# A change to a kernel

A Trainium2 kernel in Tile for eight cores. Each change is traced through the code before it is run; then its result is given, and at the end why.

## The inputs

From the reference program:

~~~python
D_MODEL = 2048
BATCH = 1
SEQ = 512
DEPTH = 1
HEAD_DIM = 128
N_HEADS = D_MODEL // HEAD_DIM
N_FOX_HEADS = N_HEADS // 2
N_NSA_HEADS = N_HEADS - N_FOX_HEADS
NSA_GROUP = 4
NSA_KV_HEADS = N_NSA_HEADS // NSA_GROUP
D_MIX = (N_FOX_HEADS + N_NSA_HEADS) * HEAD_DIM
CMP_BLOCK = 32
CMP_STRIDE = 16
SLC_BLOCK = 64
SLC_TOPK = 16
WINDOW = 512
Q_BLOCK = 128
D_FF = -(-8 * D_MODEL // (3 * 256)) * 256
RMS_EPS = 1e-6
NEG_INF = -1e30
FORCE_SCORE = 1e9
FOX_W = N_FOX_HEADS * HEAD_DIM
NSA_W = N_NSA_HEADS * HEAD_DIM
KV_W = NSA_KV_HEADS * HEAD_DIM
IN_SPLITS = (FOX_W, FOX_W, FOX_W, N_FOX_HEADS, NSA_W, KV_W, KV_W, KV_W, KV_W, KV_W, KV_W, 3 * N_NSA_HEADS)
IN_WIDTH = sum(IN_SPLITS)
kernel_name = "hybrid_fox_nsa_parallel_heads"
_drawn_inputs = setup_float32
def setup_float32(seed: int = 0) -> dict:
    key = jax.random.key(0)
    ks = jax.random.split(key, 20)
    f32 = jnp.float32
    nrm = lambda k, shape, s: jax.random.normal(k, shape, f32) * s
    gain = lambda k, shape: 1.0 + 0.02 * jax.random.normal(k, shape, f32)
    L = DEPTH
    return {
        "x": nrm(ks[0], (BATCH, SEQ, D_MODEL), 1.0),
        "attn_norm": gain(ks[1], (L, D_MODEL)),
        "w_in": nrm(ks[2], (L, D_MODEL, IN_WIDTH), D_MODEL ** -0.5),
        "fox_forget_bias": 3.0 + 0.5 * jax.random.normal(ks[3], (L, N_FOX_HEADS), f32),
        "fox_q_norm": gain(ks[4], (L, HEAD_DIM)),
        "fox_k_norm": gain(ks[5], (L, HEAD_DIM)),
        "nsa_q_norm": gain(ks[6], (L, HEAD_DIM)),
        "cmp_k_norm": gain(ks[7], (L, HEAD_DIM)),
        "slc_k_norm": gain(ks[8], (L, HEAD_DIM)),
        "win_k_norm": gain(ks[9], (L, HEAD_DIM)),
        "cmp_pos_k": nrm(ks[10], (L, CMP_BLOCK, HEAD_DIM), 0.02),
        "cmp_pos_v": nrm(ks[11], (L, CMP_BLOCK, HEAD_DIM), 0.02),
        "cmp_w_k": nrm(ks[12], (L, CMP_BLOCK, HEAD_DIM, HEAD_DIM), (CMP_BLOCK * HEAD_DIM) ** -0.5),
        "cmp_w_v": nrm(ks[13], (L, CMP_BLOCK, HEAD_DIM, HEAD_DIM), (CMP_BLOCK * HEAD_DIM) ** -0.5),
        "w_out": nrm(ks[14], (L, D_MIX, D_MODEL), D_MIX ** -0.5),
        "ffn_norm": gain(ks[15], (L, D_MODEL)),
        "w_gate": nrm(ks[16], (L, D_MODEL, D_FF), D_MODEL ** -0.5),
        "w_up": nrm(ks[17], (L, D_MODEL, D_FF), D_MODEL ** -0.5),
        "w_down": nrm(ks[18], (L, D_FF, D_MODEL), D_FF ** -0.5),
    }
def setup_float32(seed=0):
    import zlib
    import numpy as np
    out = dict(_drawn_inputs(seed))
    spreads = {}
    factors = {'attn_norm': 4.775,
     'fox_q_norm': 8.0,
     'fox_k_norm': 8.0,
     'nsa_q_norm': 8.0,
     'cmp_k_norm': 8.0,
     'slc_k_norm': 8.0,
     'win_k_norm': 8.0,
     'cmp_pos_k': 31.684,
     'cmp_pos_v': 25.34,
     'ffn_norm': 3.953}
    for name, (base, spread) in spreads.items():
        noise = np.random.default_rng([zlib.crc32(name.encode()), seed]).standard_normal(out[name].shape)
        drawn = base * np.exp(spread * noise) if base else spread * noise
        out[name] = __import__('jax').numpy.asarray(drawn.astype(out[name].dtype))
    for name, factor in factors.items():
        out[name] = (out[name] * factor).astype(out[name].dtype)
    return out
def setup_inputs():
    return {k: jnp.asarray(v).astype(jnp.bfloat16) for k, v in setup_float32(0).items()}
~~~

## The kernel

This version passes the check below. Parts that the changes do not touch are left out, as marked.

~~~python
import numpy as np
import concourse.bass as bass
from concourse import mybir
BF = mybir.dt.bfloat16
F32 = mybir.dt.float32
F16 = mybir.dt.float16
I32 = mybir.dt.int32
ACT = mybir.ActivationFunctionType
ALU = mybir.AluOpType
AX = mybir.AxisListType
G8 = [list(range(8))]
NEG = -1e30
EPS = 1e-6
SC = 128.0 ** -0.5
NT = 4
# ... lines 16 to 27 left out
def kernel(tc, ins, outs):
# ... lines 29 to 43 left out
    with (
        tc.sbuf_pool(name="cst", bufs=1) as cst,
        tc.sbuf_pool(name="wts", bufs=1) as wts,
        tc.sbuf_pool(name="act", bufs=1) as actp,
        tc.sbuf_pool(name="wk", bufs=2) as wk,
        tc.psum_pool(name="ps_mm", bufs=3) as ps_mm,
        tc.psum_pool(name="ps_s", bufs=2) as ps_s,
        tc.psum_pool(name="ps_t", bufs=2) as ps_t,
        tc.psum_pool(name="ps_o", bufs=1) as ps_o,
    ):
        nc.scalar.preload_act_table_set("natural_log_exp_and_others")
        ld = nc.sync.dma_start
        vec = cst.tile([128, 128], BF, name="vec")
        vec2 = cst.tile([128, 128], BF, name="vec2")
        xb = [actp.tile([128, 2048], BF, name=f"xb{t}", tag=f"xb{t}") for t in range(NT)]
        win = {n: wts.tile([128, 16, c], BF, name="win_" + n, tag="win_" + n) for n, c in
               (("kv", 128), ("kh", 68), ("qn", 128), ("kf", 128), ("qf", 128), ("vf", 128))}
        wout = wts.tile([128, 16, 256], BF, name="wout")
        wg = [wts.tile([128, 4, 704], BF, name=f"wg{i}") for i in range(4)]
        wx = wts.tile([128, 16, 128], BF, name="wx")
        wc = wts.tile([128, 2, 4, 128], BF, name="wc")
        xown = actp.tile([128, NT, 256], BF, name="xown")
        tab = cst.tile([128, 8], F32, name="tab")
        slope = tab[:, 0:1]
        fbias = cst.tile([128, 1], BF, name="fbias")
        nc.vector.memset(vec[:], 0.0)
        nc.vector.memset(vec2[:], 0.0)
        ld(out=vec[0:16, :], in_=ins["attn_norm"][0].rearrange("(k p) -> k p", p=128))
        def wpiece(name, c0, off, n, k0=0, k1=16):
            with nc.allow_non_contiguous_dma(reason="narrow gate columns"):
                return ld(out=win[name][:, k0:k1, c0:c0 + n], in_=w_in[:, k0:k1, bass.ds(off, n)])
        lds = []
        def load_x(t):
            lds.append(ld(out=xb[t][:], in_=x_d[t * 128:(t + 1) * 128, :]))
        for t in range(NT):
            load_x(t)
        for k0 in (0, 8):
            lds.append(wpiece("kv", 0, pid * 128 + (pid + 2) // 8 * 256 + 4104, 128, k0, k0 + 8))
        ld(out=tab[:], in_=tab_d[bass.ds(pid, 1), :].partition_broadcast(128))
        for i, n in enumerate(["fox_q_norm", "fox_k_norm", "nsa_q_norm", "cmp_k_norm", "slc_k_norm", "win_k_norm"]):
            ld(out=vec2[16 + i:17 + i, :], in_=ins[n][0:1, :])
        ld(out=vec2[22:24, :], in_=ins["ffn_norm"][0].rearrange("(k p) -> k p", p=128)[bass.ds(pid * 2, 2), :])
        ld(out=vec2[32:36, :], in_=ins["cmp_pos_k"][0])
        ld(out=vec2[36:40, :], in_=ins["cmp_pos_v"][0])
        lds.append(wpiece("kh", 0, pid * 64 + pid // 4 * 256 + 4872, 64))
        wpiece("kh", 64, pid + 3072, 1)
        wpiece("kh", 65, pid * 3 + 5640, 3)
        ld(out=fbias[:], in_=ins["fox_forget_bias"][0:1, bass.ds(pid, 1)].partition_broadcast(128))
        for k0 in (0, 8):
            lds.append(wpiece("qn", 0, pid * 128 + 3080, 128, k0, k0 + 8))
# ... lines 94 to 99 stand in the diff
        lds.append(ld(out=wout[:, 0:8], in_=ins["w_out"][0].rearrange("(k p) c -> p k c", p=128)[:, 0:8]))
        lds.append(ld(out=wout[:, 8:16], in_=ins["w_out"][0].rearrange("(k p) c -> p k c", p=128)[:, 8:16]))
        lds.append(ld(out=xown[:], in_=x_d.rearrange("(t p) c -> p t c", p=128)[:, :, bass.ds(pid * 256, 256)]))
# ... lines 103 to 115 stand in the diff
                wdn.append(actp.tile([128, 2048], BF, name=f"wdn{k}", tag=WD[k]))
            else:
                wdn.append(wts.tile([128, 2048], BF, name=f"wdn{k}", tag="win_" + WD[k]))
            lds.append(ld(out=wdn[k][0:n_, :], in_=ins["w_down"][0][k * 128:k * 128 + n_, :]))
        def chain_loads():
            for a, b in zip(lds[3:], lds):
                tc.add_manual_dep(a.ins, b.ins.name, mybir.DependencyInfo(mybir.DependencyClass.Sync, mybir.DependencyReason.DATA),
                                  reason="few loads in flight")
        ones = cst.tile([128, 128], F32, name="ones")
        nc.vector.memset(ones[:], 1.0)
        zero = cst.tile([128, 128], F32, name="zero")
        nc.vector.memset(zero[:], 0.0)
        identf = cst.tile([128, 128], F32, name="identf")
        nc.gpsimd.affine_select(out=identf[:], in_=ones[:], compare_op=ALU.is_equal, fill=0.0, base=0,
                                pattern=[[-1, 128]], channel_multiplier=1)
        ident = cst.tile([128, 128], BF, name="ident")
        nc.vector.tensor_copy(ident[:], identf[:])
        ident16 = cst.tile([128, 128], F16, name="ident16")
        nc.vector.tensor_copy(ident16[:], identf[:])
        epst = cst.tile([128, 1], F32, name="epst")
        nc.vector.memset(epst[:], EPS)
        ones_bf = cst.tile([128, 128], BF, name="ones_bf")
        nc.vector.memset(ones_bf[:], 1.0)
# ... lines 139 to 142 left out
        def exchange(dst, src, repeat=None, rearrange=None):
            with tc.collective(replica_groups=G8, shared_outs=[dst], sems=1) as cc:
                (recv,) = cc.sems
                inc = cc.remote_dma_broadcast_einops(dst, src, remote_sem=recv, repeat=repeat, rearrange=rearrange)
                cc.wait_inc(recv, inc, acquire=[dst])
        def rstd(dst, ms_in, scale):
            p, n = dst.shape[0], dst.shape[-1]
            tmp = wk.tile([128, 32], F32, name="rs_tmp")
            nc.scalar.activation(tmp[0:p, 0:n], ms_in, ACT.Ln, bias=epst[0:p], scale=scale)
            nc.scalar.activation(dst, tmp[0:p, 0:n], ACT.Exp, scale=-0.5)
        gT = cst.tile([128, 128], F32, name="gT")
        def gains(v, c0, c1):
            gps = ps_t.tile([128, 1024], BF, name="tp")
            nc.tensor.transpose(gps[:, 0:128], v[:], ident[:])
            nc.vector.tensor_copy(gT[:, c0:c1], gps[:, c0:c1])
        xT = [actp.tile([128, 16, 128], F16, name=f"xT{t}", tag=f"xT{t}") for t in range(NT)]
        hxs = {}
        def stats(t):
            hxs[t] = wk.tile([128, 2048], F16, name="hx", tag="hx")
            ssx = wk.tile([128, 2], F32, name="ssx")
            nc.scalar.activation(hxs[t][:], xb[t][:], ACT.Square, accum_out=ssx[:, 0:1])
# ... lines 164 to 166 left out
        def scale(t, rx):
            nc.vector.tensor_scalar(out=hxs[t][:], in0=xb[t][:], scalar1=rx[:], scalar2=None, op0=ALU.mult)
        def xpose(t, i):
            tp = ps_t.tile([128, 1024], F16, name="tp")
# ... lines 171 to 174 left out
        def xevac(t, i, tp, act=False):
# ... lines 176 to 178 left out
            else:
                nc.vector.tensor_tensor(out=xT[t][:, i * 8:i * 8 + 8, :], in0=tp[:].rearrange("p (a b) -> p a b", a=8),
                                        in1=gT[:, i * 8:i * 8 + 8].unsqueeze(2).to_broadcast([128, 8, 128]), op=ALU.mult)
        hT = {n: actp.tile([128, 512], F16, name=n + "T") for n in ("qf", "kf", "qn", "ks", "kw")}
        vf = actp.tile([128, NT, 128], F16, name="vf")
        vnsa = actp.tile([128, NT, 2, 128], F16, name="vnsa")
        kvp = actp.tile([128, 512], F16, name="kvp")
        kvall = actp.tile([128, 8, 512], F16, name="kvall")
        khp = actp.tile([128, NT, 64], F16, name="khp")
        khall = actp.tile([128, 8, NT, 64], F16, name="khall", tag="khall")
        fb = actp.tile([128, 512], F32, name="fb")
        z = actp.tile([128, NT, 4], F32, name="z")
        gates = actp.tile([128, NT, 3], F32, name="gates")
        kcT = actp.tile([128, 32], F16, name="kcT")
        vcT = actp.tile([128, 128], F16, name="vcT")
        nc.vector.memset(vcT[:], 0.0)
        vc = actp.tile([128, 128], F16, name="vc")
        pc = actp.tile([128, NT, 128], F16, name="pc")
        nc.vector.memset(pc[:], 0.0)
        oT = [actp.tile([128, 2, 128], F16, name=f"oT{t}") for t in range(NT)]
        x1 = [actp.tile([128, 256], F32, name=f"x1_{t}") for t in range(NT)]
        pay = [actp.tile([128, 258], BF, name=f"pay{t}") for t in range(NT)]
        fin = [actp.tile([128, 256], BF, name=f"fin{t}") for t in range(NT)]
        oall, x1all = {}, {}
        ut = cst.tile([128, 128], F32, name="ut")
        nc.gpsimd.affine_select(out=ut[:], in_=ones[:], compare_op=ALU.is_ge, fill=0.0, base=0,
                                pattern=[[1, 128]], channel_multiplier=-1)
        trib = cst.tile([128, 128], BF, name="trib")
        nc.gpsimd.affine_select(out=trib[:], in_=zero[:], compare_op=ALU.is_ge, fill=NEG, base=0,
                                pattern=[[-1, 128]], channel_multiplier=1)
        kpos = cst.tile([128, 512], F32, name="kpos")
        nc.gpsimd.iota(kpos[:], pattern=[[1, 512]], base=0, channel_multiplier=0, allow_small_or_imprecise_dtypes=True)
        abias = cst.tile([128, 512], F32, name="abias")
        cb0 = cst.tile([128, 32], F32, name="cb0")
        cbias = cst.tile([128, NT, 32], F32, name="cbias")
        gqk = cst.tile([128, 3], F32, name="gqk")
        gkv = cst.tile([128, 3], F32, name="gkv")
        def late_consts():
            gains(vec2, 16, 40)
            nc.vector.tensor_copy(gqk[:], gT[:, 16:19])
            nc.vector.tensor_scalar(out=gqk[:, 0:1], in0=gT[:, 16:17], scalar1=SC, scalar2=None, op0=ALU.mult)
            nc.vector.tensor_scalar(out=gqk[:, 2:3], in0=gT[:, 18:19], scalar1=SC, scalar2=None, op0=ALU.mult)
            nc.vector.scalar_tensor_tensor(out=gkv[:, 0:1], in0=gT[:, 20:21], scalar=tab[:, 1:2], in1=tab[:, 3:4], op0=ALU.mult, op1=ALU.add)
            nc.vector.scalar_tensor_tensor(out=gkv[:, 1:2], in0=gT[:, 21:22], scalar=tab[:, 2:3], in1=gkv[:, 0:1], op0=ALU.mult, op1=ALU.add)
        def bias_consts():
            nc.vector.tensor_scalar(out=abias[:], in0=kpos[:], scalar1=slope, scalar2=None, op0=ALU.mult)
            nc.gpsimd.affine_select(out=abias[:, 384:512], in_=abias[:, 384:512], compare_op=ALU.is_ge, fill=NEG, base=0,
                                    pattern=[[-1, 128]], channel_multiplier=1)
            nc.vector.tensor_scalar(out=cb0[:], in0=kpos[:, 0:32], scalar1=slope, scalar2=16.0, op0=ALU.mult, op1=ALU.mult)
# ... lines 228 to 251 stand in the diff
            nc.vector.tensor_copy(kh[:], ps[0:68, :])
            tp = ps_s.tile([128, 512], F32, name="s")
            for t in range(NT):
                nc.tensor.transpose(tp[:, t * 68:(t + 1) * 68], kh[:, t * 128:(t + 1) * 128], identf[0:68, 0:68])
            tv = tp[:, 0:272].rearrange("p (t c) -> p t c", t=NT)
# ... lines 257 to 269 stand in the diff
            nc.scalar.activation(y[:, 1, :], y[:, 0, :], ACT.Abs)
            nc.scalar.activation(y[:, 2, :], y[:, 1, :], ACT.Exp, scale=-1.0)
            nc.scalar.activation(y[:, 3, :], y[:, 2, :], ACT.Ln, bias=onec[:])
            lf = wk.tile([128, NT], F32, name="lf")
            nc.vector.scalar_tensor_tensor(out=lf[:], in0=y[:, 0, :], scalar=0.0, in1=y[:, 3, :], op0=ALU.min, op1=ALU.subtract)
            cps = ps_s.tile([128, 512], F32, name="s")
            for t in range(NT):
                lfb = wk.tile([128, 128], F32, name="lfb")
                nc.vector.tensor_scalar(out=lfb[:], in0=ones[:], scalar1=lf[:, t:t + 1], scalar2=-1.0, op0=ALU.mult, op1=ALU.mult)
                nc.tensor.matmul(cps[:, t * 128:(t + 1) * 128], lhsT=lfb[:], rhs=ut[:], start=True, stop=True)
            nc.vector.tensor_copy(fb[:, 0:128], cps[:, 0:128])
            for t in range(1, NT):
                nc.vector.tensor_scalar(out=fb[:, t * 128:(t + 1) * 128], in0=cps[:, t * 128:(t + 1) * 128],
                                        scalar1=fb[:, t * 128 - 1:t * 128], scalar2=None, op0=ALU.add)
            ge = wk.tile([128, NT, 3], F32, name="ge")
            nc.scalar.activation(ge[:], z[:, :, 1:4], ACT.Exp, scale=-1.0)
            nc.vector.tensor_scalar(out=ge[:], in0=ge[:], scalar1=1.0, scalar2=None, op0=ALU.add)
            nc.vector.reciprocal(gates[:], ge[:])
        def kv_prep():
            kv = kvall[:].rearrange("p (j g) f -> p j g f", g=2)
            nc.vector.tensor_copy(hT["ks"][:], kv[:, 2, bass.ds(grp_v, 1), :].rearrange("p o f -> p (o f)"))
            nc.scalar.copy(hT["kw"][:], kv[:, 3, bass.ds(grp_a, 1), :].rearrange("p o f -> p (o f)"))
        def v_prep():
            kh = khall[:].rearrange("p (i g h) t d -> p i g h t d", i=2, g=2)
            for i in range(2):
                nc.vector.tensor_copy(vnsa[:, :, i, :].rearrange("p t (h d) -> p h t d", h=2),
                                      kh[:, i, bass.ds(grp_v, 1)].rearrange("p o h t d -> p (o h) t d"))
        def compress():
            sel = actp.tile([128, 2, 4, 2, 31], F16, name="sel")
            kflat = kvall[:].rearrange("p r f -> p (r f)")
            cps = ps_o.tile([128, 512], F32, name="o")
            cpay = actp.tile([128, 2, 62], F32, name="cpay")
            for j in range(2):
                for g in range(2):
                    nc.vector.tensor_tensor(out=sel[:, j, :, g, :].rearrange("p i n -> p n i"), in0=kflat[:, bass.ds(pid_v * 4 + 512 * (2 * j + g), 496)].rearrange("p (n s) -> p n s", s=16)[:, :, 0:4],
                                            in1=gT[:, 32 + 4 * j:36 + 4 * j].unsqueeze(1).to_broadcast([128, 31, 4]), op=ALU.add)
# ... lines 306 to 312 left out
        def compress_send(cpay):
            exchange(call[:], cpay[:], repeat="R p j n -> S p R j n")
        def compress_norm():
            raw = wk.tile([128, 2, 31], F32, name="craw", bufs=1)
            cv = call[:].rearrange("p r j (g n) -> p j g n r", g=2)
            for j in range(2):
                nc.vector.reduce_sum(raw[:, j, :], cv[:, j, bass.ds(grp_v, 1), :, :].rearrange("p o n r -> p (o n) r"), axis=AX.X)
            sq = wk.tile([128, 31], F32, name="csq", bufs=1)
            nc.vector.tensor_tensor(out=sq[:], in0=raw[:, 0, :], in1=raw[:, 0, :], op=ALU.mult)
            mp = ps_o.tile([128, 512], F32, name="o")
            nc.tensor.matmul(mp[:, 0:31], lhsT=ones[:], rhs=sq[:], start=True, stop=True)
            cr = wk.tile([128, 31], F32, name="crs", bufs=1)
            rstd(cr[:], mp[:, 0:31], 1.0 / 128)
            nc.vector.scalar_tensor_tensor(out=kcT[:, 0:31], in0=raw[:, 0, :], scalar=gT[:, 19:20], in1=cr[:], op0=ALU.mult, op1=ALU.mult)
            nc.vector.tensor_copy(vcT[:, 0:31], raw[:, 1, :])
            tp = ps_t.tile([128, 1024], F16, name="tp")
            nc.tensor.transpose(tp[:, 0:128], vcT[:], ident16[:])
            nc.scalar.copy(vc[:], tp[:, 0:128])
        pTs = {}
        um = {}
        def unit_s(b, t):
            L = 128 * (t + 1)
            qn, kn = {"f": ("qf", "kf"), "s": ("qn", "ks"), "w": ("qn", "kw")}[b]
            S = ps_s.tile([128, 512], F32, name="s")
            nc.tensor.matmul(S[:, 0:L], lhsT=hT[qn][:, t * 128:(t + 1) * 128], rhs=hT[kn][:, 0:L], start=True, stop=(b != "f"))
            if b == "f":
                nc.tensor.matmul(S[:, L - 128:L], lhsT=ident[:], rhs=trib[:], start=False, stop=True)
            bias = fb[:, 0:L] if b == "f" else abias[:, 512 - L:512]
            tb = wk.tile([128, 512], F32, name="sm_t", tag="f32s", bufs=3)
            nm = wk.tile([128, 4], F32, name="sm_n", bufs=4)
            nc.vector.tensor_tensor_reduce(out=tb[:, 0:L], in0=S[:, 0:L], in1=bias, scale=-1.0, scalar=3e38,
                                           op0=ALU.add, op1=ALU.min, accum_out=nm[:, 0:1])
            pe = wk.tile([128, 512], F16, name="sm_p", tag="sm_p", bufs=3)
            nc.scalar.activation(pe[:, 0:L], tb[:, 0:L], ACT.Exp, bias=nm[:, 0:1], scale=-1.0, accum_out=nm[:, 1:2])
            um[b, t] = (nm, pe)
        def unit_p(b, t):
            L = 128 * (t + 1)
            nm, pe = um.pop((b, t))
            nc.vector.reciprocal(nm[:, 2:3], nm[:, 1:2])
            p = wk.tile([128, 512], F16, name="p_hat", tag="p_hat", bufs=3)
            if b == "f":
                nc.vector.tensor_scalar(out=p[:, 0:L], in0=pe[:, 0:L], scalar1=nm[:, 2:3], scalar2=None, op0=ALU.mult)
            else:
                gi = 1 if b == "s" else 2
                nc.vector.tensor_scalar(out=p[:, 0:L], in0=pe[:, 0:L], scalar1=nm[:, 2:3], scalar2=gates[:, t, gi:gi + 1],
                                        op0=ALU.mult, op1=ALU.mult)
            um[b, t] = p
        def unit_t(b, t):
            transposed(um.pop((b, t)), t + 1, (b, t), 0 if b == "s" else 1)
        def transposed(p, nb, key, eng):
            tp = ps_t.tile([128, 1024], F16, name="tp")
            for j in range(nb):
                nc.tensor.transpose(tp[:, j * 128:(j + 1) * 128], p[:, j * 128:(j + 1) * 128], ident16[:])
            pT = actp.tile([128, nb * 128], F16, name="pT_%s_%d" % key)
            if eng == 0:
                nc.vector.tensor_copy(pT[:], tp[:, 0:nb * 128])
# ... lines 369 to 406 stand in the diff
            wp = ps_s.tile([128, 512], F32, name="s")
            n = 0
            for b in range(2):
                for rr in range(8):
                    nc.tensor.matmul(wp[:, 0:256], lhsT=oall[t][:, rr, b, :], rhs=wout[:, b * 8 + rr, :], start=(n == 0), stop=(n == 15))
                    n += 1
            nc.vector.tensor_tensor(out=x1[t][:], in0=wp[:, 0:256], in1=xown[:, t, :], op=ALU.add)
            sq = wk.tile([128, 256], BF, name="sq1")
            st = wk.tile([128, 1], F32, name="st1")
            nc.scalar.activation(sq[:], x1[t][:], ACT.Square, accum_out=st[:])
            nc.vector.tensor_copy(pay[t][:, 256:258].bitcast(F32), st[:])
            xbs[t] = wk.tile([128, 256], BF, name="x1b")
            nc.vector.tensor_copy(xbs[t][:], x1[t][:])
        xbs = {}
        def stage_Wt(t):
            xb = xbs[t]
            tp = ps_t.tile([128, 1024], BF, name="tp")
            for i in range(2):
                nc.tensor.transpose(tp[:, i * 128:(i + 1) * 128], xb[:, i * 128:(i + 1) * 128], ident[:])
            nc.vector.tensor_tensor(out=pay[t][:, 0:256].rearrange("p (a b) -> p a b", a=2),
                                    in0=tp[:, 0:256].rearrange("p (a b) -> p a b", a=2),
                                    in1=gT[:, 22:24].unsqueeze(2).to_broadcast([128, 2, 128]), op=ALU.mult)
            x1all[t] = actp.tile([128, 8, 258], BF, name=f"x1all{t}", tag=f"xb{t}")
            exchange(x1all[t][:].bitcast(I32), pay[t][:].bitcast(I32), repeat="R p f -> S p R f")
        r2s = {}
        def pre(t):
            ms = wk.tile([128, 2], F32, name="ms1")
            st = wk.tile([128, 8], F32, name="st8")
            nc.gpsimd.tensor_copy(st[:], x1all[t][:, :, 256:258].bitcast(F32).rearrange("p r o -> p (r o)"))
            for h in (4, 2, 1):
                nc.gpsimd.tensor_tensor(out=st[:, 0:h], in0=st[:, 0:h], in1=st[:, h:2 * h], op=ALU.add)
            nc.gpsimd.tensor_scalar(out=ms[:, 0:1], in0=st[:, 0:1], scalar1=1.0 / 2048, scalar2=EPS, op0=ALU.mult, op1=ALU.add)
            nc.gpsimd.tensor_tensor(out=ms[:, 1:2], in0=ms[:, 0:1], in1=mhalf[:], op=ALU.pow)
            rb = wk.tile([128, 128], F32, name="rb")
            nc.vector.tensor_scalar(out=rb[:], in0=ones[:], scalar1=ms[:, 1:2], scalar2=None, op0=ALU.mult)
            r2s[t] = rb
        def stage_GU(t, mid=None):
            def mts(ps, w, nm):
                for m in range(nm):
                    for k in range(16):
                        nc.tensor.matmul(ps[:, m * 128:(m + 1) * 128], lhsT=w(k)[:, m * 128:(m + 1) * 128],
                                         rhs=x1all[t][:, k // 2, (k % 2) * 128:(k % 2 + 1) * 128], start=(k == 0), stop=(k == 15))
            hh = wk.tile([128, 6, 128], BF, name="hh")
            pg = mm_tile()
            mts(pg, lambda k: wg[k // 4][:, k % 4, 0:512], 4)
            rp = ps_s.tile([128, 512], F32, name="s")
            nc.tensor.matmul(rp[:, 0:128], lhsT=r2s[t][:], rhs=identf[:], start=True, stop=True)
            r2 = wk.tile([128, 128], F32, name="r2")
            nc.vector.tensor_copy(r2[:], rp[:, 0:128])
            pu = mm_tile()
            mts(pu, lambda k: wu[k // 4][:, k % 4, 0:512], 4)
            px = mm_tile()
            mts(px[:, 0:128], lambda k: wg[k // 4][:, k % 4, 512:640], 1)
            mts(px[:, 128:256], lambda k: wu[k // 4][:, k % 4, 512:640], 1)
            mts(px[:, 256:384], lambda k: wx[:, k, :], 1)
            gs = wk.tile([128, 4, 128], BF, name="gs", tag="sm_p", bufs=3)
            r2b = r2[:].unsqueeze(1).to_broadcast([128, 4, 128])
            nc.vector.tensor_tensor(out=gs[:], in0=pg[:].rearrange("p (a b) -> p a b", a=4), in1=r2b, op=ALU.mult)
            sg = wk.tile([128, 4, 128], BF, name="sg", tag="p_hat", bufs=3)
            nc.scalar.activation(sg[:], gs[:], ACT.Silu)
            us = wk.tile([128, 4, 128], BF, name="us")
            nc.vector.tensor_tensor(out=us[:], in0=pu[:].rearrange("p (a b) -> p a b", a=4), in1=r2b, op=ALU.mult)
            nc.vector.tensor_tensor(out=hh[:, 0:4, :], in0=us[:], in1=sg[:], op=ALU.mult)
            if mid:
                mid()
            xs = wk.tile([128, 3, 128], BF, name="xs")
            nc.vector.tensor_tensor(out=xs[:], in0=px[:, 0:384].rearrange("p (a b) -> p a b", a=3),
                                    in1=r2[:].unsqueeze(1).to_broadcast([128, 3, 128]), op=ALU.mult)
            sx = wk.tile([128, 2, 128], BF, name="sx")
            nc.scalar.activation(sx[:, 0, :], xs[:, 0, :], ACT.Silu)
            nc.scalar.activation(sx[0:64, 1, :], xs[0:64, 2, :], ACT.Silu)
            nc.vector.tensor_tensor(out=hh[:, 4, :], in0=xs[:, 1, :], in1=sx[:, 0, :], op=ALU.mult)
            u5 = wk.tile([64, 128], BF, name="u5")
            nc.vector.tensor_copy(u5[:], xs[64:128, 2, :])
            nc.vector.tensor_tensor(out=hh[0:64, 5, :], in0=u5[:], in1=sx[0:64, 1, :], op=ALU.mult)
            return hh
        def stage_D(t, hh):
            dpay = wk.tile([128, 8, 256], BF, name="dpay", tag="hx")
            drcv = wk.tile([128, 8, 256], BF, name="drcv", tag="oall", bufs=2)
            for c in range(4):
# ... lines 487 to 490 left out
                dst = dpay[:, 2 * c:2 * c + 2, :].rearrange("p a b -> p (a b)")
                if c % 2 == 0:
                    nc.scalar.copy(dst, dp[:])
                else:
                    nc.vector.tensor_copy(dst, dp[:])
            exchange(drcv[:], dpay[:], rearrange="R p S f -> S p R f")
            drs[t] = drcv
        def stage_F(t):
            drcv = drs[t]
            if t == NT - 1:
                rp = ps_o.tile([128, 512], F32, name="o")
                for rr in range(8):
                    nc.tensor.matmul(rp[:, 0:256], lhsT=ident[:], rhs=drcv[:, rr, :], start=(rr == 0), stop=(rr == 7))
                nc.vector.tensor_tensor(out=fin[t][:], in0=rp[:, 0:256], in1=x1[t][:], op=ALU.add)
            else:
                rs = wk.tile([128, 256], F32, name="dsum")
                nc.vector.reduce_sum(rs[:], drcv[:].rearrange("p r f -> p f r"), axis=AX.X)
                nc.vector.tensor_tensor(out=fin[t][:], in0=rs[:], in1=x1[t][:], op=ALU.add)
            oout = actp.tile([128, 8, 256], BF, name="oout", tag=("khall", "kvall")[t % 2])
            exchange(oout[:], fin[t][:], repeat="R p f -> S p R f")
            ld(out=out[t * 128:(t + 1) * 128, :], in_=oout[:].rearrange("p r f -> p (r f)"))
        E = mybir.EngineType
        with tc.manual_schedule(engines={E.PE, E.Activation, E.DVE, E.Pool}):
            gains(vec, 0, 16)
            rx = stats(0)
            scale(0, rx)
            tps = {}
            for t in range(NT):
                for i in range(2):
                    tps[t, i] = xpose(t, i)
# ... lines 521 to 623 stand in the diff
            stage_D(1, hs[1])
            hs[3] = stage_GU(3, mid=lambda: stage_F(1))
            stage_D(2, hs[2])
            stage_D(3, hs[3])
            stage_F(2)
            stage_F(3)
~~~

## The check

Each version is built for the chip and then run in the instruction-level simulator with its race detector on. The run must end, and the outputs must be finite and agree with the reference within bounds. A version can fail by a data race, a semaphore race, a deadlock, NaN or inf, wrong values, a read of memory that it has not written, or a refusal by the build. The simulator fills memory that was never written with NaN and refuses most reads of bytes that still belong to an earlier tile. Tile gives a tile its slot at its first write; tiles of one tag take their slots in the order in which the code first writes them, while other ready work may be reordered; a deadlock over slots is found when the kernel is built.

## Change 1, to the kernel above

~~~diff
--- before.py
+++ after.py
@@ -94,6 +94,8 @@
         for n, off in (("kf", 1024), ("qf", 0), ("vf", 2048)):
             for k0 in (0, 8):
                 lds.append(wpiece(n, 0, pid * 128 + off, 128, k0, k0 + 8))
+                if n == "qf" and k0 == 8:
+                    gated = lds[-1]
             if n == "kf":
                 for j, nn in enumerate(("cmp_w_k", "cmp_w_v")):
                     lds.append(ld(out=wc[:, j], in_=ins[nn][0].rearrange("l d e -> d l e")))
@@ -103,13 +105,15 @@
         wg_d = ins["w_gate"][0].rearrange("(k p) c -> p k c", p=128)
         wu_d = ins["w_up"][0].rearrange("(k p) c -> p k c", p=128)
         for i in range(4):
-            lds.append(ld(out=wg[i][:], in_=wg_d[:, i * 4:i * 4 + 4, :]))
+            for j in (0, 2):
+                lds.append(ld(out=wg[i][:, j:j + 2], in_=wg_d[:, i * 4 + j:i * 4 + j + 2, :]))
         wu, wdn = [], []
         WU = ("kv", "qn", "kf", "qf")
         WD = ("xT0", "xT1", "xT2", "xT3", "vf", "kh")
         def load_wu(i):
             wu.append(wts.tile([128, 4, 704], BF, name=f"wu{i}", tag="win_" + WU[i]))
-            lds.append(ld(out=wu[i][:], in_=wu_d[:, i * 4:i * 4 + 4, :]))
+            for j in (0, 2):
+                lds.append(ld(out=wu[i][:, j:j + 2], in_=wu_d[:, i * 4 + j:i * 4 + j + 2, :]))
         def load_wd(k):
             n_ = 128 if k < 5 else 64
             if k < 4:
@@ -228,24 +232,29 @@
             for t in range(NT):
                 nc.gpsimd.affine_select(out=cbias[:, t, :], in_=cb0[:], compare_op=ALU.is_ge, fill=NEG, base=128 * t - 31,
                                         pattern=[[-16, 32]], channel_multiplier=1)
-        def piece_t(ps, name, t, c=128):
+        def piece_t(ps, name, t, c=128, at=None):
+            at = t if at is None else at
             for k in range(16):
-                nc.tensor.matmul(ps[0:c, t * 128:(t + 1) * 128], lhsT=win[name][:, k, :], rhs=xT[t][:, k, :], start=(k == 0), stop=(k == 15))
+                nc.tensor.matmul(ps[0:c, at * 128:(at + 1) * 128], lhsT=win[name][:, k, :], rhs=xT[t][:, k, :], start=(k == 0), stop=(k == 15))
         def mm_tile():
             return ps_mm.tile([128, 512], F32, name="mm")
         def sq_of(ps):
-            sq = wk.tile([128, 512], BF, name="sq")
-            nc.scalar.activation(sq[:], ps[:], ACT.Square)
+            sq = wk.tile([128, 256], BF, name="sq")
+            nc.scalar.activation(sq[:], ps[:, 0:256], ACT.Square)
             return sq
         def normed(dst, ps, sq, gain, pw):
             sp = ps_s.tile([128, 512], F32, name="s")
-            nc.tensor.matmul(sp[:], lhsT=ones_bf[:], rhs=sq[:], start=True, stop=True)
-            cf = wk.tile([128, 512], F32, name="cf", tag="f32s", bufs=3)
-            nc.scalar.activation(cf[:], sp[:], ACT.Ln, bias=epst[:], scale=1.0 / 128)
+            nc.tensor.matmul(sp[:, 0:256], lhsT=ones_bf[:], rhs=sq[:], start=True, stop=True)
+            cf = wk.tile([128, 256], F32, name="cf")
+            nc.scalar.activation(cf[:], sp[:, 0:256], ACT.Ln, bias=epst[:], scale=1.0 / 128)
             nc.scalar.activation(cf[:], cf[:], ACT.Exp, scale=pw)
-            nc.vector.scalar_tensor_tensor(out=dst, in0=ps[:], scalar=gain, in1=cf[:], op0=ALU.mult, op1=ALU.mult)
-        def send_kv(ps, sq):
-            normed(kvp[:], ps, sq, gkv[:, 1:2], tab[:, 4:5])
+            return nc.vector.scalar_tensor_tensor(out=dst, in0=ps[:, 0:256], scalar=gain, in1=cf[:], op0=ALU.mult, op1=ALU.mult)
+        def send_kv_a(psA, sqA):
+            normed(kvp[:, 0:256], psA, sqA, gkv[:, 1:2], tab[:, 4:5])
+        def send_kv_b(psB, sqB):
+            last = normed(kvp[:, 256:512], psB, sqB, gkv[:, 1:2], tab[:, 4:5])
+            tc.add_manual_dep(gated.ins, last.ins.name, mybir.DependencyInfo(mybir.DependencyClass.Sync, mybir.DependencyReason.DATA),
+                              reason="the key exchange goes first")
             exchange(kvall[:], kvp[:], repeat="R p f -> S p R f")
         def proj_kh(ps):
             kh = wk.tile([68, 512], F32, name="kh", tag="f32s", bufs=3)
@@ -257,13 +266,15 @@
             nc.vector.tensor_copy(khp[:], tv[:, :, 0:64])
             nc.vector.tensor_copy(z[:], tv[:, :, 64:68])
             exchange(khall[:], khp[:], repeat="R p t d -> S p R t d")
-        def v_fox(ps):
-            vT = wk.tile([128, 512], F16, name="vT", bufs=1)
-            nc.scalar.copy(vT[:], ps[:])
+        def v_copy(ps):
+            vT = wk.tile([128, 256], F16, name="vT")
+            nc.scalar.copy(vT[:], ps[:, 0:256])
+            return vT
+        def v_fox(h, vT):
             tp = ps_t.tile([128, 1024], F16, name="tp")
-            for t in range(NT):
+            for t in range(2):
                 nc.tensor.transpose(tp[:, t * 128:(t + 1) * 128], vT[:, t * 128:(t + 1) * 128], ident16[:])
-            nc.vector.tensor_copy(vf[:].rearrange("p t d -> p (t d)"), tp[:, 0:512])
+            nc.vector.tensor_copy(vf[:, 2 * h:2 * h + 2, :].rearrange("p t d -> p (t d)"), tp[:, 0:256])
         def fox_gate():
             y = wk.tile([128, 4, NT], F32, name="zy")
             nc.vector.tensor_tensor(out=y[:, 0, :], in0=z[:, :, 0], in1=fbias[:].to_broadcast([128, NT]), op=ALU.add)
@@ -369,38 +380,39 @@
             else:
                 nc.scalar.copy(pT[:], tp[:, 0:nb * 128])
             pTs[key] = pT
-        def attend_cmp():
+        def attend_cmp(h):
+            t0 = 2 * h
             S = ps_s.tile([128, 512], F32, name="s")
-            for t in range(NT):
-                nc.tensor.matmul(S[:, t * 32:t * 32 + 31], lhsT=hT["qn"][:, t * 128:(t + 1) * 128], rhs=kcT[:, 0:31], start=True, stop=True)
-            sb = wk.tile([128, NT, 31], F32, name="c_s", bufs=1)
-            nc.vector.tensor_tensor(out=sb[:], in0=S[:, 0:128].rearrange("p (t n) -> p t n", t=NT)[:, :, 0:31], in1=cbias[:, :, 0:31], op=ALU.add)
-            mx = wk.tile([128, 4, NT], F32, name="c_m", bufs=1)
+            for t in range(2):
+                nc.tensor.matmul(S[:, t * 32:t * 32 + 31], lhsT=hT["qn"][:, (t0 + t) * 128:(t0 + t + 1) * 128], rhs=kcT[:, 0:31], start=True, stop=True)
+            sb = wk.tile([128, 2, 31], F32, name="c_s")
+            nc.vector.tensor_tensor(out=sb[:], in0=S[:, 0:64].rearrange("p (t n) -> p t n", t=2)[:, :, 0:31], in1=cbias[:, t0:t0 + 2, 0:31], op=ALU.add)
+            mx = wk.tile([128, 4, 2], F32, name="c_m")
             nc.vector.reduce_max(mx[:, 0, :], sb[:], axis=AX.X)
             nc.vector.tensor_scalar(out=mx[:, 1, :], in0=mx[:, 0, :], scalar1=-1e29, scalar2=None, op0=ALU.max)
-            nc.vector.tensor_tensor(out=sb[:], in0=sb[:], in1=mx[:, 1, :].unsqueeze(2).to_broadcast([128, NT, 31]), op=ALU.subtract)
+            nc.vector.tensor_tensor(out=sb[:], in0=sb[:], in1=mx[:, 1, :].unsqueeze(2).to_broadcast([128, 2, 31]), op=ALU.subtract)
             nc.scalar.activation(sb[:], sb[:], ACT.Exp)
+            return sb, mx
+        def cmp_probs(h, sb, mx):
+            t0 = 2 * h
             nc.vector.reduce_sum(mx[:, 2, :], sb[:], axis=AX.X)
             nc.vector.tensor_scalar(out=mx[:, 2, :], in0=mx[:, 2, :], scalar1=1e-30, scalar2=None, op0=ALU.max)
             nc.vector.reciprocal(mx[:, 3, :], mx[:, 2, :])
-            nc.vector.tensor_tensor(out=mx[:, 3, :], in0=mx[:, 3, :], in1=gates[:, :, 0], op=ALU.mult)
-            nc.vector.tensor_tensor(out=pc[:, :, 0:31], in0=sb[:], in1=mx[:, 3, :].unsqueeze(2).to_broadcast([128, NT, 31]), op=ALU.mult)
-        def cmp_xpose():
-            transposed(pc[:].rearrange("p t n -> p (t n)"), NT, ("c", 0), 1)
-        def pv_nsa(t):
+            nc.vector.tensor_tensor(out=mx[:, 3, :], in0=mx[:, 3, :], in1=gates[:, t0:t0 + 2, 0], op=ALU.mult)
+            nc.vector.tensor_tensor(out=pc[:, t0:t0 + 2, 0:31], in0=sb[:], in1=mx[:, 3, :].unsqueeze(2).to_broadcast([128, 2, 31]), op=ALU.mult)
+        def cmp_xpose(h):
+            transposed(pc[:, 2 * h:2 * h + 2, :].rearrange("p t n -> p (t n)"), 2, ("c", h), 1)
+        def pv(t):
             o = ps_o.tile([128, 512], F32, name="o")
+            for j in range(t + 1):
+                nc.tensor.matmul(o[:, 0:128], lhsT=vf[:, j, :], rhs=pTs["f", t][:, j * 128:(j + 1) * 128], start=(j == 0), stop=(j == t))
             first = True
             for i, b in enumerate("sw"):
                 for j in range(t + 1):
-                    nc.tensor.matmul(o[:, 0:128], lhsT=vnsa[:, j, i, :], rhs=pTs[b, t][:, j * 128:(j + 1) * 128], start=first, stop=False)
+                    nc.tensor.matmul(o[:, 128:256], lhsT=vnsa[:, j, i, :], rhs=pTs[b, t][:, j * 128:(j + 1) * 128], start=first, stop=False)
                     first = False
-            nc.tensor.matmul(o[:, 0:128], lhsT=vc[:], rhs=pTs["c", 0][:, t * 128:(t + 1) * 128], start=False, stop=True)
-            nc.scalar.copy(oT[t][:, 1, :], o[:, 0:128])
-        def pv_fox(t):
-            o = ps_o.tile([128, 512], F32, name="o")
-            for j in range(t + 1):
-                nc.tensor.matmul(o[:, 0:128], lhsT=vf[:, j, :], rhs=pTs["f", t][:, j * 128:(j + 1) * 128], start=(j == 0), stop=(j == t))
-            nc.scalar.copy(oT[t][:, 0, :], o[:, 0:128])
+            nc.tensor.matmul(o[:, 128:256], lhsT=vc[:], rhs=pTs["c", t // 2][:, (t % 2) * 128:(t % 2 + 1) * 128], start=False, stop=True)
+            nc.scalar.copy(oT[t][:].rearrange("p b f -> p (b f)"), o[:, 0:256])
             oall[t] = wk.tile([128, 8, 2, 128], F16, name="oall", tag="oall", bufs=2)
             exchange(oall[t][:], oT[t][:], repeat="R p b f -> S p R b f")
         def stage_W(t):
@@ -521,103 +533,113 @@
                     if t == 2 and i == 1:
                         late_consts()
                         bias_consts()
-                        pkv, pkh = mm_tile(), mm_tile()
-                        piece_t(pkv, "kv", 0)
-                        piece_t(pkv, "kv", 1)
+                        pa, pb, pkh = mm_tile(), mm_tile(), mm_tile()
+                        piece_t(pa, "kv", 0)
+                        piece_t(pa, "kv", 1)
                     if i == 0 and t + 1 < NT:
                         rx = stats(t + 1)
                     xevac(t, i, tps[t, i], act=(t >= 2 and i == 1))
                     if i == 0 and t + 1 < NT:
                         scale(t + 1, rx)
-            piece_t(pkv, "kv", 2)
-            piece_t(pkv, "kv", 3)
-            sq = sq_of(pkv)
+            sqa = sq_of(pa)
+            piece_t(pb, "kv", 2, at=0)
+            send_kv_a(pa, sqa)
+            piece_t(pb, "kv", 3, at=1)
+            sqb = sq_of(pb)
             piece_t(pkh, "kh", 0, 68)
-            send_kv(pkv, sq)
+            send_kv_b(pb, sqb)
             for t in range(1, NT):
                 piece_t(pkh, "kh", t, 68)
-            pq = mm_tile()
-            piece_t(pq, "qn", 0)
-            proj_kh(pkh)
-            for t in range(1, NT):
-                piece_t(pq, "qn", t)
-            sq = sq_of(pq)
             load_wu(0)
-            ps = {n: None for n in ("kf", "qf", "vf")}
-            fillers = [(n, t) for n in ("kf", "qf", "vf") for t in range(NT)]
-            hooks = {}
-            def fill(k=1):
-                for _ in range(k):
-                    if not fillers:
-                        return
+            GAIN = {"qn": gqk[:, 2:3], "kf": gqk[:, 1:2], "qf": gqk[:, 0:1]}
+            fillers = [(n, t) for h in range(2) for n in ("qn", "kf", "qf", "vf") for t in (2 * h, 2 * h + 1)]
+            pend, cur = [], {}
+            def later(n, h, ps):
+                if n == "vf":
+                    vT = v_copy(ps)
+                    pend.append(lambda: v_fox(h, vT))
+                else:
+                    sq = sq_of(ps)
+                    pend.append(lambda: normed(hT[n][:, h * 256:h * 256 + 256], ps, sq, GAIN[n], -0.5))
+            def fill():
+                n = None
+                if fillers:
                     n, t = fillers.pop(0)
-                    if t == 0:
-                        ps[n] = mm_tile()
-                    piece_t(ps[n], n, t)
-                    if (n, t) in (("qf", 0), ("vf", 0)):
-                        m = {"qf": "kf", "vf": "qf"}[n]
-                        normed(hT[m][:], ps[m], hooks[m], gqk[:, 1:2] if m == "kf" else gqk[:, 0:1], -0.5)
-                    if t == 3 and n != "vf":
-                        hooks[n] = sq_of(ps[n])
-                        load_wu(2 if n == "kf" else 3)
-                    if (n, t) == ("vf", 3):
-                        v_fox(ps["vf"])
+                    if t % 2 == 0:
+                        cur[n] = mm_tile()
+                    piece_t(cur[n], n, t, at=t % 2)
+                todo = pend[:]
+                del pend[:]
+                for f in todo:
+                    f()
+                if n and t % 2 == 1:
+                    later(n, t // 2, cur.pop(n))
+                    if n == "vf" and t == 3:
                         for k in range(6):
                             load_wd(k)
                         chain_loads()
-            fill(1)
-            load_wu(1)
-            normed(hT["qn"][:], pq, sq, gqk[:, 2:3], -0.5)
-            fill(1)
+                    elif t == 3:
+                        load_wu({"qn": 1, "kf": 2, "qf": 3}[n])
+            fill()
+            proj_kh(pkh)
+            fill()
+            fill()
             fox_gate()
+            fill()
             kv_prep()
             cpay = compress()
             compress_send(cpay)
-            units = [(b, t) for t in range(NT) for b in "sw"] + [("f", t) for t in range(NT)]
+            units = [(b, t) for h in range(2) for bs in ("sw", "f") for t in (2 * h, 2 * h + 1) for b in bs]
+            units.insert(6, None)
             nu = len(units)
-            for i in range(nu + 2):
-                if i < nu:
+            cs = {}
+            for i in range(16):
+                if i < nu and units[i]:
                     unit_s(*units[i])
                 if i == 1:
                     v_prep()
-                if 1 <= i <= nu:
+                if 1 <= i <= nu and units[i - 1]:
                     unit_p(*units[i - 1])
-                if i >= 2:
+                if 2 <= i < nu + 2 and units[i - 2]:
                     unit_t(*units[i - 2])
                 fill()
+                if i == 4:
+                    compress_norm()
                 if i == 5:
-                    compress_norm()
+                    cs[0] = attend_cmp(0)
+                if i == 6:
+                    cmp_probs(0, *cs[0])
                 if i == 7:
-                    attend_cmp()
+                    cmp_xpose(0)
+                    pv(0)
                 if i == 9:
-                    cmp_xpose()
+                    pv(1)
+                    cs[1] = attend_cmp(1)
                 if i == 10:
-                    pv_nsa(0)
+                    cmp_probs(1, *cs[1])
                 if i == 11:
-                    pv_fox(0)
-                    pv_nsa(1)
+                    cmp_xpose(1)
                 if i == 12:
-                    pv_fox(1)
-                    pv_nsa(2)
+                    stage_W(0)
                 if i == 13:
-                    pv_fox(2)
-                    pv_nsa(3)
-            pv_fox(3)
-            stage_W(0)
-            stage_W(1)
-            stage_Wt(0)
-            pre(0)
-            stage_W(2)
-            stage_Wt(1)
-            pre(1)
+                    stage_Wt(0)
+                if i == 14:
+                    pv(2)
+                    stage_W(1)
+                if i == 15:
+                    stage_Wt(1)
+                    pre(0)
+                    pv(3)
+                    pre(1)
             for i in range(4):
                 nc.vector.tensor_copy(wx[:, i * 4:i * 4 + 4, 0:64], wg[i][:, :, 640:704])
                 nc.vector.tensor_copy(wx[:, i * 4:i * 4 + 4, 64:128], wu[i][:, :, 640:704])
             hs, drs = {}, {}
+            hs[0] = stage_GU(0)
+            stage_W(2)
+            stage_W(3)
             stage_Wt(2)
             pre(2)
-            hs[0] = stage_GU(0)
-            stage_W(3)
             hs[1] = stage_GU(1, mid=lambda: (stage_Wt(3), pre(3)))
             stage_D(0, hs[0])
             hs[2] = stage_GU(2, mid=lambda: stage_F(0))
~~~

### Trace

1. Hunks in order.
   - Loads: `gated` names the second `qf` piece. The `wg` and `wu` loads are split into k-halves.
   - Projections: `piece_t` gains `at`. `sq_of` and `normed` work on 256 columns, and `cf` becomes its own tag in `wk` with two slots. `send_kv` is split, with a manual edge between `gated` and the last `normed` write.
   - `v_fox` is halved and `vT` gets two slots.
   - `attend_cmp` is split by `h`, with `c_s` and `c_m` at two slots. `pT_c_0` and `pT_c_1` replace one tile.
   - `pv` puts the fox and nsa outputs in one `o` bank.
   - Driver: a third early `mm` tile, eight filler pairs, a new unit order with a `None`, and earlier `stage_W`, `pre` and `stage_GU(0)`.

2. Does the manual edge close a cycle? In the passing `chain_loads`, `a` comes from `lds[3:]` and is the later load, so the first argument waits on the second. Hence `gated` waits for the DVE write of `kvp[:, 256:512]`.
   - That write needs `xT`, `win["kv"]`, `gkv` (from `vec2` and `tab`) and `sqb`. PE also runs `piece_t(pkh, "kh", 0, 68)` ahead of it, which needs `win["kh"]`.
   - All these loads are coded before the `qf` pieces, and the chain only makes later loads wait on earlier ones. Nothing ahead of `last` on PE, ACT, DVE or Pool reads `qf`, `vf`, `wout` or `wg`.
   - `manual_schedule` lists PE, Activation, DVE and Pool only, so SP's order is not pinned. Even in code order, every load that `last` needs stands ahead of `gated`. There is no cycle.

3. Split loads: `wg[i][:, j:j + 2]` for j=0 and j=2 takes source rows `i*4+j` to `i*4+j+2`, which covers all four k. `wu` is the same. Appended order is wg, wu0, wu1 (filler qn,3), wu2 (kf,3), wu3 (qf,3), then wd. Each `wu` is coded after the last `piece_t` on the weight whose slot it takes: wu0 after kv, wu1 after qn. The wd loads follow (vf,3), after which no `piece_t` reads `xT`. The chain only runs backwards through this list.

4. `ps_mm` has three slots: pa, pb, pkh. The fourth tile, qn half 0, takes pa's slot; pa's last reader is `normed` in `send_kv_a`, already issued. The fifth, kf half 0, takes pb's, read last in `send_kv_b`. The sixth, qf half 0, takes pkh's, read by `nc.vector.tensor_copy(kh[:], ps[0:68, :])` in `proj_kh`, coded after the first `fill`. The seventh, vf half 0, takes qn's; qn's pending `normed` runs in the `fill` that issues (kf,0). From there each filler tile drains at most one fill after it completes, so at most two filler tiles are live.

5. Fill trips. Before the loop: qn0, qn1, kf0 (+normed qn h0), kf1. In the loop:
   - i=0 qf0 (+normed kf), i=1 qf1, i=2 vf0 (+normed qf), i=3 vf1, i=4 qn2 (+`v_fox(0)`), i=5 qn3.
   - i=6 kf2 (+normed qn h1), i=7 kf3, i=8 qf2 (+normed kf h1), i=9 qf3, i=10 vf2 (+normed qf h1), i=11 vf3, i=12 `v_fox(1)` alone.

   Closures bind `n`, `h`, `ps` and `vT` as parameters or locals of `later`, so no stale loop variable is read.

6. Units: indices 0 to 5 are s0, w0, s1, w1, f0, f1; index 6 is None; 7 to 12 are s2, w2, s3, w3, f2, f3; nu=13.
   - Is `hT` written before each read? s0 at i=0 has qn h0. f0 at i=4 has kf from i=0 and qf from i=2. s2 at i=7 has qn from i=6. f2 at i=11 has kf from i=8 and qf from i=10. f3 follows at i=12.
   - At i=6, 7 and 8 the None is skipped by the three guards. The last `unit_t` is i=14.

7. Are the `pTs` entries and V ready for `pv`?
   - `pv(0)` at i=7: s0 at i=2, w0 at i=3, f0 at i=6, c0 just before it, `vf` from i=4, `vc` from i=4.
   - `pv(1)` at i=9: f1 at i=7.
   - `pv(2)` at i=14: f2 at i=13, c1 at i=11, `vf` at i=12.
   - `pv(3)` at i=15: f3 at i=14.

   `cmp_probs(0)` at i=6 reads `sb` from i=5 and `gates` from `fox_gate`.

8. Two groups share a bank in `pv`. The second starts with `start=first` on columns 128:256. The Trainium skill's PSUM page says this clears the bank's written bits and not its data. Group one has had its last matmul by then, so columns 0:128 keep their sums, and `nc.scalar.copy` reads 0:256 after both. Fox lands in b=0 and nsa in b=1, as in the removed code. The same reasoning covers halves 0 and 1 in `piece_t` and the disjoint `attend_cmp` columns.

9. Index check: `pc[:, 2*h:2*h+2, :]` gives 256 columns, `nb=2`, and `pTs["c", t // 2]` with `t % 2` selects the right block; for t=3 that is h=1, columns 128:256. `vf[:, 2*h:2*h+2, :]` is filled from `tp[:, 0:256]`. `GAIN` maps qn to 2, kf to 1 and qf to 0, as the removed calls did.

10. `oall` has two slots. oall[2], written in the i=14 exchange, needs oall[0] free; `stage_W(0)` read it at i=12. oall[3] at i=15 needs `stage_W(1)`, at i=14. `drcv` of `stage_D(0)` takes oall[2]'s slot, read by `stage_W(2)` before it. Could `pre(0)` on Pool block the oall[3] exchange in a ring of cores? It awaits only `x1all[0]`, sent at i=13 by every core, ahead of that exchange. No ring forms.

11. `rb` has two slots: `pre(2)` reuses that of `pre(0)`, read by the `rp` matmul in `stage_GU(0)`, coded earlier. `pre(3)` runs in `mid` of `stage_GU(1)`, after that stage's `rp` matmul. `x1b`: `stage_W(2)` follows `stage_Wt(0)`, and `stage_W(3)` follows `stage_Wt(1)`. The `wx` copies wait only on `wg` and `wu` loads, both independent of later DVE work.

12. Space: `cf` adds 2×1024 bytes and `sq` gives back 2×512; `vT`, `c_s`, `c_m` and the c-tiles are level, so growth is 1024 bytes. A rounded sum, with `call` taken as 3968 bytes, gives wts 67584, act about 85280, cst about 9056 and wk about 50240, near 212160 against about 212,800. This is tight but inside. Some allocations sit in left-out lines, so the total is not exact.

13. Legality: the new ops are narrower forms of existing ones, except the `nc.scalar.copy` into `oT[t]`, which now takes 256 columns at once. `tensor_tensor` in `attend_cmp` has one PSUM input, and Pool gains no PSUM operand. `normed` reads `ps` from PSUM and `cf` from SBUF.

14. Weighing: no ordering, index or value fault was found. The riskiest new access is the `gated` load's wait on a later-coded DVE write; it closes because `win["kv"]` and `win["kh"]` are loaded ahead of the `qf` pieces. The remaining doubt is the narrow SBUF margin and how the builder takes a forward edge. The forecast is a pass.

Verdict before the run: it passes the check (chance of passing: 81 in 100).

### Result

The version passed the check.

## Why change 1 passed

A near version read memory that it had not written, or went out of bounds:

~~~text
concourse.bass_interp.WorkerFailure: Worker process crashed during simulation: 1 (exit code 1), 2 (exit code 1), 3 (exit code 1), 4 (exit code 1), 5 (exit code 1), 6 (exit code 1), 7 (exit code 1), 8 (exit code 1)
Worker 1 raised RuntimeError: Attempt to read data for sbuf tensor qnT_216 (id: 44) accessed memory that's uninitialized
(The other workers' errors are in this exception's `raised`, and on stderr.)
~~~

From that version to this one:

~~~diff
--- before.py
+++ after.py
@@ -591,14 +591,15 @@
             compress_send(cpay)
             units = [(b, t) for h in range(2) for bs in ("sw", "f") for t in (2 * h, 2 * h + 1) for b in bs]
+            units.insert(6, None)
             nu = len(units)
             cs = {}
-            for i in range(15):
-                if i < nu:
+            for i in range(16):
+                if i < nu and units[i]:
                     unit_s(*units[i])
                 if i == 1:
                     v_prep()
-                if 1 <= i <= nu:
+                if 1 <= i <= nu and units[i - 1]:
                     unit_p(*units[i - 1])
-                if 2 <= i < nu + 2:
+                if 2 <= i < nu + 2 and units[i - 2]:
                     unit_t(*units[i - 2])
                 fill()
@@ -619,14 +620,16 @@
                 if i == 11:
                     cmp_xpose(1)
+                if i == 12:
                     stage_W(0)
-                if i == 12:
+                if i == 13:
                     stage_Wt(0)
-                    pre(0)
+                if i == 14:
                     pv(2)
                     stage_W(1)
-                if i == 13:
+                if i == 15:
                     stage_Wt(1)
+                    pre(0)
+                    pv(3)
                     pre(1)
-                    pv(3)
             for i in range(4):
                 nc.vector.tensor_copy(wx[:, i * 4:i * 4 + 4, 0:64], wg[i][:, :, 640:704])
~~~

The narrow point is when the second half of `hT["qn"]` is written. Each `normed` of a filler tile is deferred by `pend` to the fill after the one that finishes its tile. Four fills run before the loop, so (qn,2) is issued at i=4 and (qn,3) at i=5. The `normed` that writes `hT["qn"][:, 256:512]` follows in the fill at i=6.

Inside a trip `unit_s` stands ahead of `fill()`. Without the gap, s2 would be unit 6 and would read `hT["qn"][:, 256:384]` at i=6, before any write. `units.insert(6, None)`, with the three guards, moves s2 to i=7, one trip after the write.

The near version lacks that line. Its "Attempt to read data for sbuf tensor qnT_216 ... uninitialized" fits exactly this read. By the code, its f2 would also have read `hT["qf"]` at i=10, ahead of that trip's fill, which writes it; this was not run to that point. The gap puts f2 at i=11.

The deciding rule comes from the code's issue order, and the near message confirms it: a read issued before the first write sees unwritten memory.

On a chip. No chip run of this version is shown, and a pass in the simulator leaves that open.

The trace in hindsight. Steps 5 and 6 decided it: "s2 at i=7 has qn from i=6" recounts exactly, as does "f2 at i=11 has kf from i=8 and qf from i=10." Step 14 named the `gated` wait as riskiest, whereas the near version broke at the margin step 6 had closed. The result settles step 2's forward edge, which the build accepted, and step 12's space doubt. Step 12 rested on a guessed size for `call` and on left-out allocations; its four pool sums do add up to 212160.

To carry over. When projections are halved and their last write is deferred by one fill, count the trip in which each half is written and the trip and place in which its first reader is issued; one shifted unit decides whether the read precedes the write.
